# A change to a kernel

A Trainium2 kernel in raw Bass. Each change is traced through the code before it is run; then its result is given, and at the end why.

## The inputs

From the reference program:

~~~python
D_MODEL = 2048
BATCH = 1
SEQ = 256
DEPTH = 1
EPS = 1e-6
HEAD_DIM = 128
GLA_HEADS = 4
GLA_DK = 64
GLA_DV = 128
GLA_GATE_RANK = 16
GLA_TAU = 16.0
GLA_CHUNK = 64
DIL_HEADS = 12
DIL_PATTERNS = ((128, 1), (512, 4), (2048, 16))
ROPE_THETA = 500000.0
ROPE_DIM = HEAD_DIM // 4
MASK_VALUE = -1e30
PEER_HEADS = 8
PEER_NKEYS = 128
PEER_NEXPERTS = PEER_NKEYS * PEER_NKEYS
PEER_QDIM = 256
PEER_TOPK = 16
PEER_TOKEN_BLOCK = 128
GLA_QK_W = GLA_HEADS * GLA_DK
GLA_V_W = GLA_HEADS * GLA_DV
DIL_W = DIL_HEADS * HEAD_DIM
MIX_W = GLA_V_W + DIL_W
IN_SPLITS = (GLA_QK_W, GLA_QK_W, GLA_V_W, GLA_GATE_RANK, GLA_GATE_RANK, GLA_V_W, DIL_W, DIL_W, DIL_W)
IN_W = sum(IN_SPLITS)
MEM_LEN = 256
MIX_W_2 = D_MODEL
LRU_W = MIX_W_2 // 4
LRU_BLOCKS = 4
LRU_CONV = 4
LRU_C = 8.0
ML_W = 3 * MIX_W_2 // 8
ML_HEADS = 4
ML_DH = ML_W // ML_HEADS
ML_QKV_BLOCK = 4
ML_CONV = 4
ML_CHUNK = 128
MO_W = MIX_W_2 - LRU_W - ML_W
MO_HEADS = 6
MO_DH = MO_W // MO_HEADS
MOBA_BLOCK = 256
XA_DH = 128
def setup_inputs(seed=0):
    out = dict(first_inputs(seed))
    for name, value in second_inputs(seed + 1).items():
        if name != "x":
            out[name + "_2"] = value
    return out
def setup_inputs(seed=0):
    import zlib
    import numpy as np
    out = dict(_drawn_inputs(seed))
    spreads = {}
    factors = {'gla_bias_f': 2.737,
     'gla_out_g': 3.418,
     'q_norm_g': 5.546,
     'k_norm_g': 5.154,
     'mix_norm_g_2': 2.759,
     'lru_conv_b_2': 2.798,
     'lru_ba_2': 23.104,
     'lru_bx_2': 8.0,
     'ml_conv_b_2': 5.744,
     'ml_bi_2': 64.0,
     'ml_norm_g_2': 8.0,
     'xa_norm_g_2': 8.0,
     'mem_norm_g_2': 8.0,
     'final_norm_g_2': 7.48}
    for name, (base, spread) in spreads.items():
        noise = np.random.default_rng([zlib.crc32(name.encode()), seed]).standard_normal(out[name].shape)
        drawn = base * np.exp(spread * noise) if base else spread * noise
        out[name] = jnp.asarray(drawn.astype(out[name].dtype))
    for name, factor in factors.items():
        out[name] = (out[name] * factor).astype(out[name].dtype)
    return out
~~~

## The kernel

This version passes the check below. Parts that the changes do not touch are left out, as marked.

~~~python
import math
from contextlib import ExitStack
import numpy as np
import concourse.bass as bass
from concourse import mybir
F32 = mybir.dt.float32
F32R = mybir.dt.float32r
U32 = mybir.dt.uint32
I32 = mybir.dt.int32
ALU = mybir.AluOpType
ACT = mybir.ActivationFunctionType
AX = mybir.AxisListType
P = 128
D = 2048
T = 256
NT = T // P
KC = D // P
EPS = 1e-6
LN_EPS = 1e-5
NEG = -1e30
GLA_H, GLA_DK, GLA_DV, GLA_RANK, GLA_CHUNK, GLA_TAU = 4, 64, 128, 16, 64, 16.0
DIL_H, HD = 12, 128
# ... lines 23 to 25 left out
PEER_H, PEER_K, PEER_TOP = 8, 128, 16
LRU_W, ML_W, MO_W = 512, 768, 768
ML_H, ML_DH, ML_C = 4, 192, P
MLC = ML_W // ML_C
MO_H, XA_H = 6, 4
# ... lines 31 to 65 left out
    return np.ascontiguousarray(b.reshape(MO_H, NT, P, T).transpose(2, 0, 1, 3), dtype=np.float32).reshape(P, -1)
def pack(parts):
    at, n = {}, 0
    for name, a in parts.items():
        at[name] = (n, a.shape[1])
        n += a.shape[1]
    return np.ascontiguousarray(np.concatenate(list(parts.values()), axis=1)), at
def shaped(ap, *dims):
    if len(dims) == 1:
        return ap
    names = "abcd"[:len(dims)]
    return ap.rearrange(f"p ({' '.join(names)}) -> p {' '.join(names)}", **dict(zip(names, dims)))
GATE_M = 72
class Area:
    def __init__(self, *aps):
        self.aps = list(aps)
        self.used = [0] * len(aps)
    def take(self, *dims, parts=P):
        n = int(np.prod(dims))
        for i, ap in enumerate(self.aps):
            if self.used[i] + n <= ap.shape[1]:
                at = self.used[i]
                self.used[i] += n
                return shaped(ap[0:parts, at:at + n], *dims)
        raise ValueError(f"no room for {dims}")
class Chain:
    def __init__(self, eng, sem, count=0):
        self.eng, self.sem, self.count = eng, sem, count
# ... lines 94 to 97 left out
class Program:
    def __init__(self, nc, ctx, ins, out, where):
        self.nc, self.ctx, self.ins, self.out, self.where = nc, ctx, ins, out, where
        self.chunks = self.used = self.groups = 0
# ... lines 102 to 108 left out
        self.act_t = self.sb("act_t", KC * T)
        self.act_r = self.rounded("act_r", KC * T)
        self.mix_t = self.sb("mix_t", KC * T)
        self.mix_r = self.rounded("mix_r", KC * T)
        self.mem_kv = self.sb("mem_kv", 2 * XA_H * T)
        self.mem_kv_r = self.rounded("mem_kv_r", 2 * XA_H * T)
        self.h = self.sb("h", 13312)
        self.h_r = self.rounded("h_r", 13312)
        self.const = self.sb("const", n_const)
        self.sums = self.sb("sums", NT * 4 + 2)
        self.work = self.sb("work", 6144)
        self.work_r = self.rounded("work_r", 6144)
        self.banks = [ctx.enter_context(nc.psum_tensor(f"bank{i}", [P, 512], F32)) for i in range(8)]
        self.x3 = shaped(self.x[:, :], NT, D)
        self.act3 = shaped(self.act_t[:, :], KC, T)
        self.mix3 = shaped(self.mix_t[:, :], KC, T)
# ... lines 125 to 128 left out
        self.sums3 = shaped(self.sums[:, 0:NT * 4], NT, 4)
        self.squared, self.square_count = self.lasting_sem("squared"), 0
# ... lines 131 to 135 left out
        self.group_done = self.lasting_sem("group_done")
        self.group_out = {False: self.lasting_sem("group_out"), True: self.lasting_sem("group_added")}
    def sb(self, name, n):
        return self.ctx.enter_context(self.nc.sbuf_tensor(name, [P, n], F32))
    def rounded(self, name, n):
        return self.nc.alloc_sbuf_tensor_at(name, [P, n], F32R, offset=self.nc.sbuf_base - 4 * n)
    def lasting_sem(self, name):
        return self.ctx.enter_context(self.nc.semaphore(name))
    def sem(self, name):
        self.stage_sems.append(self.nc.alloc_semaphore(name=name))
        return self.stage_sems[-1]
    def recycle(self):
# ... lines 148 to 151 left out
            def _(pool):
                for a in starts:
                    b = a
                    while b in nums:
                        b += 1
                    pool.sem_clear(range(a, b))
        for s in self.stage_sems:
            self.nc.release_semaphore(s)
        self.stage_sems = []
# ... lines 161 to 166 stand in the diff
DEEP = 2
SLOTS = 16 // DEEP
PER_TICK = 4 // DEEP
AHEAD = 3
class Job:
    def __init__(self, w, kind, dest, act, m=P, keep=None, add=False, deep=None):
        self.w, self.kind, self.dest, self.act, self.m, self.add = w, kind, dest, act, m, add
        self.keep = keep or m
        self.blocks, _, _, self.cols = w.shape
        self.groups = self.cols // m if kind == "feat" else NT
# ... lines 177 to 182 stand in the diff
        return [(self, b, s) for b in range(self.blocks) for s in range(self.chunks)]
    def in_pairs(self):
        return [(self, b + e, s) for b in range(0, self.blocks, 2) for s in range(self.chunks) for e in range(2)]
class Chunk:
    def __init__(self, job, b, s):
        self.job, self.b, self.s = job, b, s
        self.opening, self.completing = s == 0, s == job.chunks - 1
        self.needs = []
class Stream:
    def __init__(self, k, order, banks=range(8), late_banks=None):
        self.k, self.chunks, self.taken, self.started = k, [], {}, 0
        open_blocks, turn = {}, 0
        for job, b, s in order:
# ... lines 196 to 218 left out
    def out(self, job, b):
        return self.taken[(id(job), b)]
    def at(self, job, b, s=0):
        return next(p for p, c in enumerate(self.chunks) if c.job is job and c.b == b and c.s == s)
    def load(self, sp, p):
        c = self.chunks[p]
        if c.load_wait is not None:
            sp.wait_ge(*c.load_wait)
        src = c.job.w[0] if c.job.kind == "fold" else c.job.w[c.b]
        deep = c.job.deep
        at = deep * (c.b * c.job.chunks + c.s if c.job.kind == "fold" else c.s)
        dst = shaped(self.k.pieces[:, c.slot, 0:deep * c.job.cols], deep, c.job.cols)
        sp.dma_start(dst, src[:, at:at + deep, :]).then_inc(self.k.loaded[c.slot], 16)
        self.started = p + 1
    def start(self, sp):
        for p in range(min(SLOTS, len(self.chunks))):
            self.load(sp, p)
class Beside:
    def __init__(self):
        self.load, self.scalar, self.vector, self.tensor, self.pool = [], [], [], [], []
    def runner(self, eng, programs):
        tasks = [[0, program(eng)] for program in programs]
        def at(tick):
            for task in tasks:
                while task[0] <= tick:
                    task[0] = next(task[1], math.inf)
# ... lines 245 to 251 stand in the diff
    beside = beside or Beside()
    chunks = stream.chunks
    act_high, act_low = k.sem(name + "_act_high"), k.sem(name + "_act_low")
    plain = lambda ap: ap.bitcast(F32)
    def high(c):
        return k.pieces_r[:, SLOTS + c.slot, 0:c.job.deep * c.job.cols]
    def low(c):
# ... lines 259 to 266 left out
    def split_high(act, n):
        src, hi, lo = splits[n]
        act.activation(hi, src, ACT.Copy).then_inc(act_high, 1)
    def split_low(dve, n):
        src, hi, lo = splits[n]
        dve.wait_ge(act_high, n + 1)
        dve.tensor_tensor(lo, src, plain(hi), ALU.subtract).then_inc(act_low, 1)
    def take_out(eng, c):
        job = c.job
        for g, i in enumerate(c.banks):
            eng.wait_ge(k.group_done, c.before + g + 1)
            if job.add:
                dst = job.dest(c.b, g)
                eng.tensor_tensor(dst, k.banks[i][:, 0:job.cols], dst, ALU.add).then_inc(k.group_out[True], 1)
            else:
                src = k.banks[i][0:job.keep, 0:T] if job.kind == "feat" else k.banks[i][:, 0:job.cols]
                eng.activation(job.dest(c.b, g), src, ACT.Copy).then_inc(k.group_out[False], 1)
    def squares(act, c):
        for g in range(NT):
            act.wait_ge(k.group_out[True], c.added_before + g + 1)
            k.square_count += 1
            act.activation(junk[:, g, c.b, :], c.job.dest(c.b, g), ACT.Square, accum_out=k.sums3[:, g, c.b:c.b + 1]).then_inc(k.squared, 1)
    def taken_at(p):
# ... lines 290 to 297 stand in the diff
            at, rest = beside.runner(sp, beside.load)
            for p in range(len(chunks)):
                at_tick(at, p - AHEAD * PER_TICK)
                if p >= stream.started:
                    stream.load(sp, p)
            rest(len(chunks) // PER_TICK - AHEAD)
            if upcoming is not None:
                upcoming.start(sp)
        if beside.pool:
            @block.gpsimd
            def _(pool):
                at, rest = beside.runner(pool, beside.pool)
                rest(0)
        @block.scalar
        def _(act):
            at, rest = beside.runner(act, beside.scalar)
            for p in range(len(chunks) + AHEAD * PER_TICK):
                at_tick(at, p - AHEAD * PER_TICK)
                if p == len(chunks) and chunks[-1].job.add:
                    k.load_sqrt(act)
# ... lines 318 to 326 stand in the diff
                    act.wait_ge(k.loaded[c.slot], 16 * (c.n // SLOTS + 1))
                    act.activation(high(c), raw(c), ACT.Copy).then_inc(k.weights_high, 1)
# ... lines 329 to 382 left out
def normalise(k, name, src3, gain, dst3, load=None, upcoming=None, late=None, summed=False):
    nc = k.nc
    xs = shaped(k.mix_t[:, :], NT, D)
    area = Area(k.work[:, :])
    ms, sd, rstd = area.take(NT), area.take(NT), area.take(NT)
    squared, meaned, rooted = k.sem(name + "_squared"), k.sem(name + "_meaned"), k.sem(name + "_rooted")
    inverted, scaled, turned = k.sem(name + "_inverted"), k.sem(name + "_scaled"), k.sem(name + "_turned")
    own_squared, scaled_act = k.sem(name + "_own_squared"), k.sem(name + "_scaled_act")
    out_act, out_dve, arrived = k.sem(name + "_out_act"), k.sem(name + "_out_dve"), k.sem(name + "_arrived")
# ... lines 392 to 394 left out
        def _(sp):
            if load is not None:
                load(sp, arrived)
            if upcoming is not None:
                upcoming.start(sp)
            if late is not None:
                late(sp)
# ... lines 402 to 458 left out
        area = Area(h[:, NT * H_W + T:])
# ... lines 460 to 463 left out
        self.top, self.den = area.take(DIL_H, NT), area.take(2, DIL_H, NT)
        area = Area(x[:, :])
# ... lines 466 to 468 left out
        self.up, self.bias = k.mem_kv[0:32, 0:512], k.mem_kv[:, 512:1024]
        area = Area(w[:, :])
        self.keep = area.take(2, NT, GLA_H, P)
        self.q_t, self.k_t = area.take(2, 2, T), area.take(2, 2, T)
        self.state = area.take(2, 2, 3, P)
        self.out_g = area.take(512)
        self.turned = shaped(w[:, 0:2048], 2 * DIL_G, T)
        self.s_sb, self.p_sb, self.pt_sb = (shaped(w[:, at:at + 1024], 2, NT, T) for at in (2048, 3072, 4096))
        self.gla_hi = shaped(k.mem_kv_r[:, 0:GLA_H * T], GLA_H, T)
        self.gla_lo = shaped(k.mem_kv_r[:, GLA_H * T:2 * GLA_H * T], GLA_H, T)
        self.act_hi, self.mix_lo = shaped(k.act_r[:, :], KC, T), shaped(k.mix_r[:, :], KC, T)
def gla_beside(k, mem, beside, gates_in, qk_in, v_in, r_in, name="gla"):
    ins, B = k.ins, dict(zip(range(4, 8), k.banks[4:8]))
    h3, gd_t, up, bias, out_g = mem.h3, mem.gd_t, mem.up, mem.bias, mem.out_g
    la, tmp, grow, k_end, keep, q_t, k_t = mem.la, mem.tmp, mem.grow, mem.k_end, mem.keep, mem.q_t, mem.k_t
    state, decay, stats = mem.state, mem.decay, mem.stats
    q_in, k_in, y = grow, la, tmp
    S = lambda n: k.sem(f"{name}_{n}")
    arrived, cleared, summed = S("arrived"), S("cleared"), S("summed")
    logits, sized, exped, logged = (S(n) for n in ("logits", "sized", "exped", "logged"))
    la_ready, sums, tails, tails_out, exp_done, dec_done, q_done, k_done, ke_done = (S(n) for n in (
        "la_ready", "sums", "tails", "tails_out", "exp_done", "dec_done", "q_done", "k_done", "ke_done"))
    q_turned, q_out, k_turned, k_out, scores, kept, incs, states, o_done, o_sq, o_ms, o_sd, y_done, silu_done, y_turned, y_high, y_low = (
        S(n) for n in ("q_turned", "q_out", "k_turned", "k_out", "scores", "kept", "incs", "states", "o_done",
                       "o_sq", "o_ms", "o_sd", "y_done", "silu_done", "y_turned", "y_high", "y_low"))
# ... lines 494 to 500 left out
    def load(sp):
        yield 0
        sp.dma_start(up, ins["gla_up"]).then_inc(arrived, 16)
        sp.dma_start(bias, ins["gla_rows"][:, 0:512]).then_inc(arrived, 16)
        sp.dma_start(out_g, ins["gla_rows"][:, 512:1024]).then_inc(arrived, 16)
# ... lines 506 to 533 left out
        for bank, src, turned in ((4, q_in, q_turned), (6, k_in, k_turned)):
# ... lines 535 to 726 left out
DIL_G = 4
# ... lines 728 to 731 left out
def rotate_beside(k, mem, beside, blocks_in, name="rotate"):
    h3, gains, ss, sd, rs, rot = mem.h3, mem.gains, mem.qk_ss, mem.qk_sd, mem.qk_rs, mem.rot
    arrived, squared, meaned, rooted, rotated = (k.sem(f"{name}_{n}") for n in ("arrived", "squared", "meaned", "rooted", "rotated"))
    cos, sin = k.c("cos", NT, HALF), k.c("sin", NT, HALF)
    at = lambda n: (H_QD, H_KD)[n % 2] + n // 2 * 512
    def load(sp):
        yield 0
        sp.dma_start(gains, shaped(k.ins["qk_gain"], 2, HD)).then_inc(arrived, 16)
    def scalar(act):
        for n, tick in enumerate(QK_TICKS):
            yield tick
            act.wait_ge(*blocks_in[n])
            for i in range(QK_HEADS):
                t, j = divmod(i, DIL_G)
                act.activation(mem.qk_junk[:, i, :], h3[:, t, at(n) + j * HD:at(n) + (j + 1) * HD], ACT.Square,
                               accum_out=ss[:, n, i:i + 1]).then_inc(squared, 1)
            act.wait_ge(meaned, n + 1)
            act.activation(sd[:, n, :], rs[:, n, :], ACT.Sqrt).then_inc(rooted, 1)
    def vector(dve):
        step = Chain(dve, k.sem(f"{name}_own"))
        for n, tick in enumerate(QK_TICKS):
# ... lines 753 to 778 left out
def dilated_beside(k, mem, beside, rotated, v_in, gla_low, in_ended, name="dilated"):
    B = dict(zip(range(4, 8), k.banks[4:8]))
    h3, turned_t, s_sb, p_sb, pt_sb, top, den = mem.h3, mem.turned, mem.s_sb, mem.p_sb, mem.pt_sb, mem.top, mem.den
    logc = k.c("logc")
    S = lambda n: k.sem(f"{name}_{n}")
    qk_turned, qk_taken, scored, biased, topped, exped, inverted, divided, turned, taken, mixed, stored, high, low = (S(n) for n in (
        "qk_turned", "qk_taken", "scored", "biased", "topped", "exped", "inverted", "divided", "turned", "taken", "mixed",
        "stored", "high", "low"))
    flat = lambda ap: ap.rearrange("p a b -> p (a b)")
    at = lambda n: (H_QD, H_KD)[n % 2] + n // 2 * 512
# ... lines 789 to 795 left out
        for n, tick in enumerate(DIL_TURN):
# ... lines 797 to 809 left out
        for n, tick in enumerate(DIL_TURN):
# ... lines 811 to 818 left out
        for h, tick in enumerate(DIL_TICKS):
# ... lines 820 to 829 left out
        for h, tick in enumerate(DIL_TICKS):
# ... lines 831 to 839 left out
        for h, tick in enumerate(DIL_TICKS):
# ... lines 841 to 851 left out
        for h, tick in enumerate(DIL_TICKS):
# ... lines 853 to 860 left out
        for h, tick in enumerate(DIL_TICKS):
# ... lines 862 to 869 left out
        for h, tick in enumerate(DIL_TICKS):
# ... lines 871 to 897 left out
    def scalar_exp(act):
        for h, tick in enumerate(DIL_TICKS):
# ... lines 900 to 903 left out
            for t in range(NT):
                act.activation(p_sb[:, h % 2, t, :], s_sb[:, h % 2, t, :], ACT.Exp, bias=top[:, h, t:t + 1],
                               accum_out=den[:, 0, h, t:t + 1]).then_inc(exped, 1)
    def scalar_take(act):
        for h, tick in enumerate(DIL_TICKS):
# ... lines 909 to 917 left out
def first_block(k, split_act, from_act, residual):
    ins = k.ins
    mem = FirstMemory(k)
# ... lines 921 to 924 left out
    def mixed(s, n):
        at = slice(n * s, n * s + n)
        return (mem.gla_hi[:, at, :], mem.gla_lo[:, at, :]) if at.start < GLA_H else (mem.act_hi[:, at, :], mem.mix_lo[:, at, :])
    out1 = Job(ins["w_out"], "tok", residual, mixed, add=True)
    order = [c for job in (gates, gla, dil) for c in job.in_order()] + out1.in_pairs()
    stream = Stream(k, order, banks=range(4), late_banks={(id(out1), 2): (4, 5), (id(out1), 3): (6, 7)})
# ... lines 931 to 936 left out
    squared, rotated = rotate_beside(k, mem, beside, [stream.out(dil, 3 * g + c) for g in range(DIL_H // DIL_G) for c in range(2)])
    last = stream.chunks[stream.at(dil, dil.blocks - 1, dil.chunks - 1)]
    low, stored = dilated_beside(k, mem, beside, rotated, [stream.out(dil, 3 * g + 2) for g in range(DIL_H // DIL_G)], gla_low,
# ... lines 940 to 942 left out
    keys_in, gain_in = k.sem("keys_in"), k.sem("gain_in")
    def load(sp):
# ... lines 945 to 947 left out
        sp.dma_start(k.x3, ins["x"].rearrange("(t p) d -> p t d", p=P)).then_inc(x_back, 16)
        yield 56
        sp.wait_ge(stored, DIL_H)
# ... lines 951 to 954 left out
        sp.dma_start(k.h[:, 10240:12288], ins["norm2_row"]).then_inc(gain_in, 16)
        yield 60
        load_query(sp, k, 1, query_in)
    beside.load.append(load)
    for s, need in ((0, (gla_low, NT)), (2, (low, 1)), (4, (low, 2)), (6, (stored, DIL_H - 2)), (7, (stored, DIL_H))):
        stream.chunks[stream.at(out1, 0, s)].needs = [need]
# ... lines 961 to 1059 stand in the diff
    w = k.ins["w_query"][head] if head < PEER_H else k.ins["xa_wkv"][head - PEER_H]
    sp.dma_start(shaped(k.h[:, (head % 2) * 4096:(head % 2 + 1) * 4096], KC, 2 * PEER_K), w) \
      .then_inc(loaded[head % 2], 16)
def peer(k, query_in, keys_in, gain_in, name="peer"):
    nc, ins, B = k.nc, k.ins, k.banks
    UNITS, K, DEPTH = NT * PEER_H, PEER_TOP, 4
    wq = shaped(k.h[:, 0:8192], 2, KC, 2 * PEER_K)
    keys = shaped(k.h[:, 8192:10240], 2 * PEER_H, PEER_K)
    gain = k.h[:, 10240:12288]
    q_t = shaped(k.h[:, 12288:13312], 2, 2, T)
# ... lines 1070 to 1089 left out
    top = area.take(2, 2, K)
# ... lines 1091 to 1097 left out
    low, total, inv = area.take(2, 1), area.take(2, 1), area.take(2, 1)
    dots = area.take(2, K)
    gelu = area.take(2, K)
    S = lambda n: k.sem(f"{name}_{n}")
    query_done, query_out, scored, stored, staged_done = S("query_done"), S("query_out"), S("scored"), S("stored"), S("staged")
# ... lines 1103 to 1105 left out
    mem_in, mem_squared, mem_meaned, mem_rooted, mem_own, mem_scaled, mem_turned, mem_out = (S(n) for n in (
# ... lines 1107 to 1110 left out
        def _(sp):
            for head in range(2, PEER_H):
                sp.wait_ge(query_done, head - 1)
                load_query(sp, k, head, query_in)
            sp.wait_ge(scored, PEER_H)
            sp.wait_ge(gained, NT)
            sp.dma_start(mem, ins["mem"].rearrange("(t p) d -> p t d", p=P)).then_inc(mem_in, 16)
            for head in range(KV0, KV1):
                sp.wait_ge(query_done, head - 1)
                load_query(sp, k, head, query_in)
# ... lines 1121 to 1139 left out
            def score(head, p):
                pe.wait_ge(query_out, head + 1)
                if head >= 2:
                    pe.wait_ge(stored, head - 1)
                for t in range(NT):
                    for c in range(2):
                        m = pe.matmul(B[6 + p][:, (t * 2 + c) * PEER_K:(t * 2 + c + 1) * PEER_K],
                                      q_t[:, p, c, t * P:(t + 1) * P], keys[:, 2 * head + c, :], start=True, stop=True)
                m.then_inc(scored, 1)
# ... lines 1149 to 1222 left out
            def gate(n, p):
                act.wait_ge(selected, n + 1)
                act.activation(e_best[:, p, :], best[:, p, :], ACT.Exp, bias=low[:, p, :], accum_out=total[:, p, :]).then_inc(gated, 1)
# ... lines 1226 to 1381 left out
S_LRU_Z, S_LRU_X, S_SPARE, S_ML_U, S_MO_Q, S_MO_K, S_MO_Z, S_ML_OZ, S_MO_V = 0, 1024, 2048, 2560, 4096, 5632, 7168, 8704, 11776
# ... lines 1383 to 1458 left out
    def load(sp):
        yield 0
        sp.dma_start(par, ins["lru_cols"]).then_inc(arrived, 16)
        sp.dma_start(wa, ins["lru_wa"]).then_inc(arrived, 16)
        sp.dma_start(wx, ins["lru_wx"]).then_inc(arrived, 16)
# ... lines 1464 to 1503 left out
    def tensor(pe):
        yield 9
        pe.wait_ge(conv_done, 2)
        pe.wait_ge(arrived, 48)
        pe.wait_ge(sums_out, 1)
        for c in range(CH):
            for g, w in enumerate((wa, wx)):
                m = pe.matmul(B[c][:, g * T:(g + 1) * T], w[:, c, :], xc[:, c, :], start=True, stop=True)
            m.then_inc(gates_in, 1)
# ... lines 1513 to 1570 left out
    def load(sp):
        yield 0
        sp.dma_start(mem.ml_cols, ins["ml_cols"]).then_inc(arrived, 16)
        sp.dma_start(blk_w, ins["ml_qkv"]).then_inc(arrived, 16)
        sp.dma_start(bias, ins["ml_rows"][:, 0:8]).then_inc(arrived, 16)
        yield 18
        sp.wait_ge(lru_gates_out, 8)
        sp.dma_start(norm_g, ins["ml_rows"][:, 8:8 + ML_W]).then_inc(norm_in, 16)
# ... lines 1579 to 1901 left out
        def take_q(half):
            for i, (bank, cs) in enumerate(((6, HALVES[half][0:2]), (7, HALVES[half][2:3]))):
                act.wait_ge(q_in, 2 * half + i + 1)
                act.activation(q_t[:, cs[0]:cs[-1] + 1, :].rearrange("p a b -> p (a b)"), B[bank][:, 0:len(cs) * T], ACT.Copy) \
                   .then_inc(q_out, 1)
# ... lines 1907 to 1938 left out
    def scalar(act):
        yield 47
        act.wait_ge(lru_done, 1)
        act.wait_ge(num_free, 3)
        act.activation(mem.lru_hi, mem.lru_z, ACT.Copy).then_inc(high, 1)
    def vector(dve):
        yield 47
        dve.wait_ge(high, 1)
        dve.tensor_tensor(mem.lru_lo, mem.lru_z, mem.lru_hi.bitcast(F32), ALU.subtract).then_inc(low, 1)
# ... lines 1948 to 1952 left out
def moba_beside(k, mem, beside, q_in, k_in, z_in, v_in, ml_done, ml_low, name="moba"):
# ... lines 1954 to 1961 left out
    def load(sp):
        for h in range(MO_H):
            yield 44 + h
            sp.wait_ge(ml_done, NT)
            sp.dma_start(flat(alibi[:, h, :, :]), ins["alibi"][:, h * NT * T:(h + 1) * NT * T]).then_inc(arrived, 16)
# ... lines 1967 to 2033 left out
    def scalar_exp(act):
        for h, tick in enumerate(MOBA_TICKS):
# ... lines 2036 to 2039 left out
            for t in range(NT):
                act.activation(p_sb[:, h % 2, t, :], s_sb[:, h % 2, t, :], ACT.Exp, bias=top[:, h, t:t + 1],
                               accum_out=den[:, 0, h, t:t + 1]).then_inc(exped, 1)
# ... lines 2043 to 2055 left out
    def scalar_split(act):
        for n, (part, tick, heads) in enumerate(((slice(6, 8), 54, 2), (slice(8, 12), 64, 6))):
            yield tick
            act.wait_ge(stored, heads)
            act.activation(mem.rest_hi[:, part, :], q[:, part.start - 6:part.stop - 6, :], ACT.Copy).then_inc(high, 1)
# ... lines 2061 to 2065 left out
def residual_beside(k, beside, away, ml_done, back):
    def load(sp):
        for i in range(8):
            yield 50 + i
            sp.wait_ge(ml_done, NT)
# ... lines 2071 to 2079 stand in the diff
    meaned, rooted, own, done, stored = (k.sem(f"{name}_{n}") for n in ("meaned", "rooted", "own", "done", "stored"))
    parts = [(t, slice(e * D // 2, (e + 1) * D // 2)) for t in range(NT) for e in range(2)]
    with nc.Block() as block:
        @block.sync
        def _(sp):
            for n, (t, cols) in enumerate(parts):
                sp.wait_ge(done, n + 1)
                sp.dma_start(k.out[t * P:(t + 1) * P, cols], y[:, t, cols]).then_inc(stored, 16)
            sp.wait_ge(stored, 16 * len(parts))
        @block.scalar
        def _(act):
            act.wait_ge(meaned, 1)
            act.activation(sd, inv, ACT.Sqrt).then_inc(rooted, 1)
        @block.vector
        def _(dve):
            dve.wait_ge(k.squared, k.square_count)
            dve.tensor_reduce(ms, k.sums3, AX.X, ALU.add).then_inc(own, 1)
            dve.wait_ge(own, 1)
            dve.tensor_scalar(inv, ms, 1.0 / D, EPS, ALU.mult, ALU.add).then_inc(meaned, 1)
            dve.wait_ge(rooted, 1)
            dve.reciprocal(inv, sd).then_inc(own, 1)
            dve.wait_ge(own, 2)
            dve.wait_ge(arrived, 16)
            for t, cols in parts:
                dve.scalar_tensor_tensor(y[:, t, cols], k.x3[:, t, cols], inv[:, t:t + 1], gain[:, cols], ALU.mult, ALU.mult).then_inc(done, 1)
# ... lines 2105 to 2140 stand in the diff
    feat = lambda at: lambda b, g: k.h[:, at(b) + g * T:at(b) + (g + 1) * T]
    gates = Job(ins["w_in_ml_gates"], "feat", lambda b, g: mem.gates_t, from_act, m=GATE_M, keep=8, deep=KC // 2)
    lru = Job(ins["w_in_lru"], "feat", feat(lambda b: (S_LRU_X, S_LRU_Z)[b]), from_act)
# ... lines 2144 to 2147 left out
    def mixed(s, n):
        at = slice(n * s, n * s + n)
        if at.start < 4:
            return mem.lru_hi[:, at, :], mem.lru_lo[:, at, :]
# ... lines 2152 to 2159 stand in the diff
    normalise(k, "norm_mix", k.x3, k.c("mix_g"), k.act3, upcoming=stream,
              late=lambda sp: sp.dma_start(away, k.x[:, :]).then_inc(spilled, 16))
    a_done = k.sem("ml_a_done")
# ... lines 2163 to 2167 left out
                         ml_done, ml_low)
    residual_beside(k, beside, away, ml_done, back)
    for e in range(2):
# ... lines 2171 to 2178 stand in the diff
    kk, n = w.shape
    return np.ascontiguousarray(w.reshape(kk // P, P, n // cols, cols).transpose(2, 1, 0, 3))
def rows(*vectors):
# ... lines 2182 to 2186 left out
def lay_out(i):
# ... lines 2188 to 2197 left out
    a["qk_gain"] = rows(i["q_norm_g"], i["k_norm_g"])
    a["w_out"] = blocks_of(i["w_out"][0], 512)
# ... lines 2200 to 2206 stand in the diff
    cut = lambda *ns: np.concatenate([w[:, at[n]:at[n + 1]] for n in ns], axis=1)
    a["w_in_ml_gates"] = blocks_of(padded(cut(5, 6), GATE_M), GATE_M)
    a["w_in_lru"] = blocks_of(cut(0, 1), 512)
# ... lines 2210 to 2216 left out
    chunks = lambda v: np.asarray(v).reshape(-1, LRU_W // P, P).transpose(2, 1, 0).reshape(P, -1)
# ... lines 2218 to 2238 left out
def kernel(**inputs):
# ... lines 2240 to 2243 left out
    ins = {name: nc.dram_tensor(f"in_{name}_dram", a.shape, mybir.dt.from_np(a.dtype), kind="ExternalInput").ap()
# ... lines 2245 to 2249 left out
~~~

## The check

Each version is built for the chip and then run in the instruction-level simulator with its race detector on. The run must end, and the outputs must be finite and agree with the reference within bounds. A version can fail by a data race, a semaphore race, a deadlock, NaN or inf, wrong values, a read of memory that it has not written, or a refusal by the build. The simulator fills memory that was never written with NaN and refuses most reads of bytes that still belong to an earlier tile.

## Change 1, to the kernel above

~~~diff
--- before.py
+++ after.py
@@ -161,6 +161,9 @@
     def load_sqrt(self, act):
         at = NT * 4
         act.activation(self.sums[:, at:at + 1], self.c("ones")[:, 0:1], ACT.Sqrt)
+    def load_exp(self, act):
+        at = NT * 4 + 1
+        act.activation(self.sums[:, at:at + 1], self.c("ones")[:, 0:1], ACT.Exp)
     def c(self, name, *dims):
         at, n = self.where[name]
         return shaped(self.const[:, at:at + n], *(dims or (n,)))
@@ -177,6 +180,7 @@
         self.deep = deep or DEEP
         self.chunks = KC // self.deep
         self.add_waits = ()
+        self.taken_beside = self.squared_beside = False
         if kind == "fold":
             self.blocks, self.chunks = 4, 4 // self.deep
     def in_order(self):
@@ -245,7 +249,7 @@
         def rest(tick):
             while any(task[0] < math.inf for task in tasks):
                 at(tick)
-                tick += 1
+                tick += 1 / PER_TICK
         return at, rest
 def project(k, stream, name, splits=(), upcoming=None, beside=None, junk=None):
     nc = k.nc
@@ -290,8 +294,7 @@
         last = p - AHEAD * PER_TICK + PER_TICK - 1
         return [chunks[last]] if 0 <= last < len(chunks) and chunks[last].completing else []
     def at_tick(at, p):
-        if p % PER_TICK == 0:
-            at(p // PER_TICK)
+        at(p / PER_TICK)
     with nc.Block() as block:
         @block.sync
         def _(sp):
@@ -318,9 +321,9 @@
                 for n in parts_at(p)[:1]:
                     split_high(act, n)
                 for c in taken_at(p):
-                    if not c.job.add:
+                    if not c.job.add and not c.job.taken_beside:
                         take_out(act, c)
-                    elif junk is not None:
+                    elif c.job.add and not c.job.squared_beside:
                         squares(act, c)
                 if p < len(chunks):
                     c = chunks[p]
@@ -961,99 +964,6 @@
     out1.add_waits = [(x_back, 16)]
     project(k, stream, "in1", split_act, beside=beside, junk=shaped(k.work[:, 1024:5120], NT, 4, 512))
     return query_in, keys_in, gain_in
-def attend(k, name, heads, q_t, k_t, v, bias, scale, out_t, area, gate=None, load=None, loads=0, upcoming=None):
-    nc, B = k.nc, k.banks
-    s_sb = area.take(2, NT, T)
-    p_sb = area.take(2, NT, T)
-    pt_sb = area.take(2, NT, T)
-    top = area.take(heads, NT)
-    den = area.take(2, heads, NT)
-    S = lambda n: k.sem(f"{name}_{n}")
-    scored, biased, topped, exped, divided, turned, taken, mixed, stored, arrived, inverted = (S(n) for n in (
-        "scored", "biased", "topped", "exped", "divided", "turned", "taken", "mixed", "stored", "arrived", "inverted"))
-    with nc.Block() as block:
-        @block.sync
-        def _(sp):
-            if load is not None:
-                load(sp, arrived)
-            if upcoming is not None:
-                upcoming.start(sp)
-        @block.tensor
-        def _(pe):
-            for i in range(heads + 3):
-                if i < heads:
-                    if i >= 2:
-                        pe.wait_ge(biased, i - 1)
-                    for t in range(NT):
-                        m = pe.matmul(B[i % 2][:, t * T:(t + 1) * T], q_t(i)[:, t * P:(t + 1) * P], k_t(i), start=True, stop=True)
-                    m.then_inc(scored, 1)
-                if 2 <= i <= heads + 1:
-                    h = i - 2
-                    pe.wait_ge(divided, 2 * h + 2)
-                    if h >= 2:
-                        pe.wait_ge(taken, h - 1)
-                    for t in range(NT):
-                        for s in range(NT):
-                            m = pe.transpose(B[2 + h % 2][:, s * T + t * P:s * T + (t + 1) * P],
-                                             p_sb[:, h % 2, t, s * P:(s + 1) * P], k.c("ident"))
-                    m.then_inc(turned, 1)
-                if i >= 3:
-                    h = i - 3
-                    pe.wait_ge(taken, h + 1)
-                    if h >= 2:
-                        pe.wait_ge(stored, h - 1)
-                    for s in range(NT):
-                        m = pe.matmul(B[4 + h % 2][:, 0:T], v(h, s), pt_sb[:, h % 2, s, :], start=s == 0, stop=s == NT - 1)
-                    m.then_inc(mixed, 1)
-        @block.vector
-        def _(dve):
-            if load is not None:
-                dve.wait_ge(arrived, 16 * loads)
-            for i in range(heads + 3):
-                if i < heads:
-                    dve.wait_ge(scored, i + 1)
-                    if i >= 2:
-                        dve.wait_ge(exped, 2 * (i - 1))
-                    flat = s_sb[:, i % 2, :, :].rearrange("p a b -> p (a b)")
-                    if bias is None:
-                        dve.tensor_scalar(flat, B[i % 2][:, :], scale, None, ALU.mult).then_inc(biased, 1)
-                    else:
-                        dve.scalar_tensor_tensor(flat, B[i % 2][:, :], scale, bias(i).rearrange("p a b -> p (a b)"),
-                                                 ALU.mult, ALU.add).then_inc(biased, 1)
-                    dve.wait_ge(biased, i + 1)
-                    dve.tensor_reduce(top[:, i, :], s_sb[:, i % 2, :, :], AX.X, ALU.max, negate=True).then_inc(topped, 1)
-                if 1 <= i <= heads:
-                    h = i - 1
-                    dve.wait_ge(exped, 2 * h + 2)
-                    dve.reciprocal(den[:, 1, h, :], den[:, 0, h, :]).then_inc(inverted, 1)
-                    dve.wait_ge(inverted, h + 1)
-                    for t in range(NT):
-                        dve.tensor_scalar(p_sb[:, h % 2, t, :], p_sb[:, h % 2, t, :], den[:, 1, h, t:t + 1], None,
-                                          ALU.mult).then_inc(divided, 1)
-                if i >= 3:
-                    h = i - 3
-                    dve.wait_ge(mixed, h + 1)
-                    if gate is None:
-                        dve.tensor_copy(out_t(h), B[4 + h % 2][:, 0:T]).then_inc(stored, 1)
-                    else:
-                        dve.tensor_tensor(out_t(h), B[4 + h % 2][:, 0:T], gate(h), ALU.mult).then_inc(stored, 1)
-        @block.scalar
-        def _(act):
-            for i in range(heads + 2):
-                if i < heads:
-                    act.wait_ge(topped, i + 1)
-                    if i >= 2:
-                        act.wait_ge(turned, i - 1)
-                    for t in range(NT):
-                        act.activation(p_sb[:, i % 2, t, :], s_sb[:, i % 2, t, :], ACT.Exp, bias=top[:, i, t:t + 1],
-                                       accum_out=den[:, 0, i, t:t + 1]).then_inc(exped, 1)
-                if i >= 2:
-                    h = i - 2
-                    act.wait_ge(turned, h + 1)
-                    if h >= 2:
-                        act.wait_ge(mixed, h - 1)
-                    act.activation(pt_sb[:, h % 2, :, :].rearrange("p a b -> p (a b)"), B[2 + h % 2][:, :], ACT.Copy) \
-                       .then_inc(taken, 1)
 SELECT_AT = (1, 2, 3, 4, 5, 6)
 GATE_AT = 8
 def load_query(sp, k, head, loaded):
@@ -2071,9 +1981,8 @@
             at = slice(i * 512, (i + 1) * 512)
             sp.dma_start(k.x[:, at], away[:, at]).then_inc(back, 16)
     beside.load.append(load)
-def last_norm(k, arrived, name="final"):
+def last_norm(k, gain, arrived, name="final"):
     nc = k.nc
-    gain = k.act_t[:, D:2 * D]
     y = shaped(k.h[:, 0:NT * D], NT, D)
     area = Area(k.work[:, :])
     ms, sd, inv = area.take(NT), area.take(NT), area.take(NT)
@@ -2105,36 +2014,237 @@
 def build(nc, ins, out, where):
     with ExitStack() as ctx:
         k = Program(nc, ctx, ins, out, where)
-        act_hi, act_lo = shaped(k.act_r[:, :], KC, T), shaped(k.act_r[:, :], KC, T)
-        mix_hi, mix_lo = shaped(k.mix_r[:, :], KC, T), shaped(k.mix_r[:, :], KC, T)
+        act_lo = shaped(k.act_r[:, :], KC, T)
+        mix_hi = shaped(k.mix_r[:, :], KC, T)
         from_act = lambda s, n=4: (mix_hi[:, n * s:n * s + n, :], act_lo[:, n * s:n * s + n, :])
-        from_mix = lambda s, n=4: (act_hi[:, n * s:n * s + n, :], mix_lo[:, n * s:n * s + n, :])
         split_act = [(k.act3[:, 4 * s:4 * s + 4, :], *from_act(s, 4)) for s in range(4)]
-        split_mix = [(k.mix3[:, 4 * s:4 * s + 4, :], *from_mix(s, 4)) for s in range(4)]
         residual = lambda b, g: k.x3[:, g, b * 512:(b + 1) * 512]
         query_in, keys_in, gain_in = first_block(k, split_act, from_act, residual)
-        junk = shaped(k.work[:, 1024:5120], NT, 4, 512)
         normalise(k, "norm2", k.x3, k.c("norm2_g"), k.act3, summed=True)
         peer(k, query_in, keys_in, gain_in)
         k.recycle()
-        second_block(k, split_act, from_act, residual)
-        mem_q_job = Job(ins["xa_wq"], "feat", lambda b, g: k.h[:, g * T:(g + 1) * T], from_act)
-        mem_q = Stream(k, mem_q_job.in_order())
-        normalise(k, "norm_xa", k.x3, k.c("xa_g"), k.act3, upcoming=mem_q)
-        column = lambda b, g: k.x3[:, g, b * 512:(b + 1) * 512]
-        mem_out = Stream(k, Job(ins["xa_wo"], "fold", column, from_mix, add=True).in_order())
-        project(k, mem_q, "mem_q", split_act, upcoming=mem_out)
-        attend(k, "memory", XA_H, lambda h: k.h[:, h * T:(h + 1) * T], lambda h: k.mem_kv[:, h * T:(h + 1) * T],
-               lambda h, s: k.mem_kv[:, XA_H * T + s * 512 + h * HD:XA_H * T + s * 512 + (h + 1) * HD], None, HD ** -0.5,
-               lambda h: k.mix3[:, h, :], Area(k.work[:, :]))
-        gain_in = k.sem("final_gain_in")
-        def load_gain(sp):
-            yield 1
-            sp.dma_start(k.act_t[:, D:2 * D], ins["final_row"]).then_inc(gain_in, 16)
-        beside = Beside()
-        beside.load.append(load_gain)
-        project(k, mem_out, "mem_out", split_mix[:1], beside=beside, junk=junk)
-        last_norm(k, gain_in)
+        gain, gain_in = second_block(k, split_act, from_act, residual)
+        last_norm(k, gain, gain_in)
+class MemoryRoom:
+    def __init__(self, k, mem):
+        area = Area(k.h[:, S_SPARE + 64:S_ML_U])
+        self.ms, self.sd, self.scale = (area.take(NT) for _ in range(3))
+        self.top, self.den = area.take(XA_H, NT), area.take(2, XA_H, NT)
+        self.q = shaped(k.h[:, 0:XA_H * T], XA_H, T)
+        self.s_sb, self.p_sb, self.pt_sb = mem.mo_s, mem.mo_p, mem.mo_pt
+        self.junk = shaped(k.h[:, S_MO_Q + MO_H * T:S_MO_Q + MO_H * T + NT * D], NT, 4, 512)
+        self.hi = shaped(k.h_r[:, S_MO_V:S_MO_V + XA_H * T], XA_H, T)
+        self.lo = shaped(k.h_r[:, S_MO_V - XA_H * T - 1024:S_MO_V - 1024], XA_H, T)
+        self.gain = k.work[:, 512:512 + D]
+def memory_beside(k, room, beside, stream, out2, mem_q, mem_out, name="xa"):
+    B = k.banks
+    first = stream.at(mem_q, 0)
+    at = lambda n: (first + n) / PER_TICK
+    x_hi, x_lo = shaped(k.mix_r[:, :], KC, T), shaped(k.act_r[:, :], KC, T)
+    gain = k.c("xa_g")
+    s_sb, p_sb, pt_sb, top, den = room.s_sb, room.p_sb, room.pt_sb, room.top, room.den
+    S = lambda n: k.sem(f"{name}_{n}")
+    x_turned, x_high, x_low, squared, summed, meaned, rooted, inverted, scale_done = (S(n) for n in (
+        "x_turned", "x_high", "x_low", "squared", "summed", "meaned", "rooted", "inverted", "scale_done"))
+    scored, biased, topped, exped, inv_done, divided, turned, taken, mixed, high, low, gain_in = (S(n) for n in (
+        "scored", "biased", "topped", "exped", "inv_done", "divided", "turned", "taken", "mixed", "high", "low", "gain_in"))
+    flat = lambda ap: ap.rearrange("p a b -> p (a b)")
+    ends = [stream.chunks[stream.at(mem_q, h, mem_q.chunks - 1)] for h in range(XA_H)]
+    turn_bank = lambda kc: 4 * (kc // 8) + kc % 8 // 2
+    turn_at = lambda kc: B[turn_bank(kc)][:, kc % 2 * T:(kc % 2 + 1) * T]
+    mix_at = lambda h: B[(5, 7, 7, 6)[h]][:, 0:T]
+    TURN_AT = (-11, -10, 0, 1)
+    def load(sp):
+        yield at(4)
+        last = stream.chunks[stream.at(out2, 3, out2.chunks - 1)]
+        sp.wait_ge(k.group_done, last.before + NT)
+        sp.dma_start(room.gain, k.ins["final_row"]).then_inc(gain_in, 16)
+    def tensor(pe):
+        def turn_x(b):
+            pe.wait_ge(*stream.out(out2, b))
+            for kc in range(4 * b, 4 * b + 4):
+                for t in range(NT):
+                    m = pe.transpose(turn_at(kc)[:, t * P:(t + 1) * P], k.x3[:, t, kc * P:(kc + 1) * P], k.c("ident"))
+                if kc % 2:
+                    m.then_inc(x_turned, 1)
+        def score(h):
+            pe.wait_ge(*stream.out(mem_q, h))
+            if h >= 1:
+                pe.wait_ge(biased, NT * h)
+            for t in range(NT):
+                m = pe.matmul(B[4][:, t * T:(t + 1) * T], room.q[:, h, t * P:(t + 1) * P], k.mem_kv[:, h * T:(h + 1) * T],
+                              start=True, stop=True)
+            m.then_inc(scored, 1)
+        def turn(h):
+            pe.wait_ge(divided, 2 * h + 2)
+            if h >= 1:
+                pe.wait_ge(taken, h)
+            for t in range(NT):
+                for s in range(NT):
+                    m = pe.transpose(B[6][:, s * T + t * P:s * T + (t + 1) * P], p_sb[:, h % 2, t, s * P:(s + 1) * P], k.c("ident"))
+            m.then_inc(turned, 1)
+        def mix(h):
+            pe.wait_ge(taken, h + 1)
+            if h >= 2:
+                pe.wait_ge(low, h - 1)
+            for s in range(NT):
+                v = XA_H * T + s * 512 + h * HD
+                m = pe.matmul(mix_at(h), k.mem_kv[:, v:v + HD], pt_sb[:, h % 2, s, :], start=s == 0, stop=s == NT - 1)
+            m.then_inc(mixed, 1)
+        for b in range(4):
+            yield at(TURN_AT[b])
+            turn_x(b)
+        yield at(4)
+        score(0)
+        yield at(5)
+        score(1)
+        yield at(6)
+        turn(0)
+        yield at(7)
+        mix(0)
+        turn(1)
+        score(2)
+        yield at(8)
+        mix(1)
+        score(3)
+        turn(2)
+        yield at(9)
+        mix(2)
+        yield at(10)
+        turn(3)
+        yield at(11)
+        mix(3)
+    def scalar(act):
+        def high_x(b):
+            for kc in range(4 * b, 4 * b + 4):
+                act.wait_ge(x_turned, kc // 2 + 1)
+                act.activation(x_hi[:, kc, :], turn_at(kc), ACT.Copy, scale=gain[:, kc:kc + 1]).then_inc(x_high, 1)
+        def squares(b):
+            for t in range(NT):
+                act.activation(room.junk[:, t, b, :], out2.dest(b, t), ACT.Square, accum_out=k.sums3[:, t, b:b + 1]).then_inc(squared, 1)
+        def take_q(h):
+            act.wait_ge(k.group_done, ends[h].before + 1)
+            act.activation(room.q[:, h, :], B[ends[h].banks[0]][:, 0:T], ACT.Copy).then_inc(k.group_out[False], 1)
+        def exp(h):
+            act.wait_ge(topped, h + 1)
+            if h >= 2:
+                act.wait_ge(turned, h - 1)
+            for t in range(NT):
+                act.activation(p_sb[:, h % 2, t, :], s_sb[:, h % 2, t, :], ACT.Exp, bias=top[:, h, t:t + 1],
+                               accum_out=den[:, 0, h, t:t + 1]).then_inc(exped, 1)
+        def take(h):
+            act.wait_ge(turned, h + 1)
+            if h >= 2:
+                act.wait_ge(mixed, h - 1)
+            act.activation(flat(pt_sb[:, h % 2, :, :]), B[6][:, :], ACT.Copy).then_inc(taken, 1)
+        def high_out(h):
+            act.wait_ge(mixed, h + 1)
+            act.activation(room.hi[:, h, :], mix_at(h), ACT.Copy).then_inc(high, 1)
+        for b in range(2):
+            yield at(TURN_AT[b])
+            high_x(b)
+            yield at(-8 + b)
+            squares(b)
+        yield at(0)
+        high_x(2)
+        yield at(1)
+        high_x(3)
+        squares(2)
+        squares(3)
+        k.load_sqrt(act)
+        yield at(2)
+        act.wait_ge(meaned, 1)
+        act.activation(room.sd, room.ms, ACT.Sqrt).then_inc(rooted, 1)
+        k.load_exp(act)
+        yield at(3)
+        take_q(0)
+        yield at(4)
+        take_q(1)
+        exp(0)
+        yield at(5)
+        exp(1)
+        yield at(6)
+        take(0)
+        take_q(2)
+        yield at(7)
+        high_out(0)
+        take(1)
+        exp(2)
+        yield at(8)
+        take_q(3)
+        high_out(1)
+        take(2)
+        exp(3)
+        yield at(9)
+        high_out(2)
+        yield at(10)
+        take(3)
+        high_out(3)
+    def vector(dve):
+        def low_x(b):
+            for kc in range(4 * b, 4 * b + 4):
+                dve.wait_ge(x_high, kc // 2 * 2 + 2)
+                dve.scalar_tensor_tensor(x_lo[:, kc, :], turn_at(kc), gain[:, kc:kc + 1], x_hi[:, kc, :].bitcast(F32),
+                                         ALU.mult, ALU.subtract).then_inc(x_low, 1)
+        def score(h):
+            dve.wait_ge(scored, h + 1)
+            if h >= 2:
+                dve.wait_ge(exped, 2 * (h - 1))
+            for t in range(NT):
+                dve.tensor_scalar(s_sb[:, h % 2, t, :], B[4][:, t * T:(t + 1) * T], room.scale[:, t:t + 1], None, ALU.mult) \
+                   .then_inc(biased, 1)
+            dve.wait_ge(biased, NT * (h + 1))
+            dve.tensor_reduce(top[:, h, :], s_sb[:, h % 2, :, :], AX.X, ALU.max, negate=True).then_inc(topped, 1)
+        def divide(h):
+            dve.wait_ge(exped, 2 * h + 2)
+            dve.reciprocal(den[:, 1, h, :], den[:, 0, h, :]).then_inc(inv_done, 1)
+            dve.wait_ge(inv_done, h + 1)
+            for t in range(NT):
+                dve.tensor_scalar(p_sb[:, h % 2, t, :], p_sb[:, h % 2, t, :], den[:, 1, h, t:t + 1], None, ALU.mult) \
+                   .then_inc(divided, 1)
+        def low_out(h):
+            dve.wait_ge(high, h + 1)
+            dve.tensor_tensor(room.lo[:, h, :], mix_at(h), room.hi[:, h, :].bitcast(F32), ALU.subtract).then_inc(low, 1)
+        for b in range(4):
+            yield at(TURN_AT[b])
+            low_x(b)
+        yield at(2)
+        dve.wait_ge(squared, NT * 4)
+        dve.tensor_reduce(room.sd, k.sums3, AX.X, ALU.add).then_inc(summed, 1)
+        dve.wait_ge(summed, 1)
+        dve.tensor_scalar(room.ms, room.sd, 1.0 / D, EPS, ALU.mult, ALU.add).then_inc(meaned, 1)
+        yield at(3)
+        dve.wait_ge(rooted, 1)
+        dve.reciprocal(room.ms, room.sd).then_inc(inverted, 1)
+        dve.wait_ge(inverted, 1)
+        dve.tensor_scalar(room.scale, room.ms, HD ** -0.5, None, ALU.mult).then_inc(scale_done, 1)
+        dve.wait_ge(scale_done, 1)
+        yield at(4)
+        score(0)
+        yield at(5)
+        divide(0)
+        score(1)
+        yield at(6)
+        divide(1)
+        yield at(7)
+        low_out(0)
+        score(2)
+        yield at(8)
+        divide(2)
+        low_out(1)
+        score(3)
+        yield at(9)
+        divide(3)
+        low_out(2)
+        yield at(10)
+        low_out(3)
+    beside.load.append(load)
+    beside.tensor.append(tensor)
+    beside.scalar.append(scalar)
+    beside.vector.append(vector)
+    for n, need in ((0, (x_low, KC // 2)), (2, (x_low, KC)), (8, (low, 2)), (11, (low, 4))):
+        stream.chunks[first + n].needs = [need]
+    return gain_in
 def second_block(k, split_act, from_act, residual):
     ins = k.ins
     mem = SecondMemory(k)
@@ -2152,8 +2262,16 @@
         at = slice(at.start - 4, at.stop - 4)
         return mem.rest_hi[:, at, :], mem.rest_lo[:, at, :]
     out2 = Job(ins["w_out_2"], "tok", residual, mixed, add=True)
+    out2.squared_beside = True
+    room = MemoryRoom(k, mem)
+    mem_q = Job(ins["xa_wq"], "feat", lambda b, g: room.q[:, b, :], from_act, deep=KC // 2)
+    mem_q.taken_beside = True
+    mem_out = Job(ins["xa_wo"], "fold", residual, lambda s, n: (room.hi[:, n * s:n * s + n, :], room.lo[:, n * s:n * s + n, :]), add=True)
     order = [c for job in (gates, lru, ml_u, ml_oz, mo_v, mo) for c in job.in_order()] + out2.in_pairs()
-    stream = Stream(k, order, banks=range(4), late_banks={(id(out2), 2): (4, 5), (id(out2), 3): (6, 7)})
+    order += [(mem_q, h, s) for h, s in ((0, 0), (1, 0), (0, 1), (1, 1), (2, 0), (2, 1), (3, 0), (3, 1))]
+    order += [(mem_out, b, 0) for b in range(3)] + [(mem_out, b, 1) for b in range(3)] + [(mem_out, 3, s) for s in range(2)]
+    stream = Stream(k, order, banks=range(4), late_banks={(id(out2), 2): (4, 5), (id(out2), 3): (6, 7),
+                                                          (id(mem_out), 2): (4, 5), (id(mem_out), 3): (6, 7)})
     away = k.nc.dram_tensor("residual_away", [P, NT * D], F32).ap()
     beside = Beside()
     spilled, back = k.sem("residual_spilled"), k.sem("residual_back")
@@ -2171,8 +2289,10 @@
         for s, needs in enumerate(([(lru_low, 1)], [(ml_low, 2)], [(ml_low, 3), (mo_low, 1)], [(mo_low, 2)])):
             stream.chunks[stream.at(out2, e, s * PER_TICK)].needs = needs
     out2.add_waits = [(back, 16 * 8)]
-    project(k, stream, "in2", split_act, beside=beside)
+    gain_in = memory_beside(k, room, beside, stream, out2, mem_q, mem_out)
+    project(k, stream, "in2", split_act, beside=beside, junk=room.junk)
     k.recycle()
+    return room.gain, gain_in
 def padded(w, n):
     return np.pad(w, ((0, 0), (0, n - w.shape[1])))
 def blocks_of(w, cols):
@@ -2200,7 +2320,7 @@
     a["x"] = i["x"][0]
     a["mem"] = i["mem_2"][0]
     a["xa_wkv"] = np.ascontiguousarray(blocks_of(i["xa_wkv_2"][0], 256)[[0, 2, 1, 3]])
-    a["xa_wq"] = blocks_of(i["xa_wq_2"][0], 512)
+    a["xa_wq"] = blocks_of(i["xa_wq_2"][0], P)
     a["xa_wo"] = np.ascontiguousarray(i["xa_wo_2"][0].reshape(4, P, 4, 512).transpose(1, 2, 0, 3).reshape(1, P, KC, 512))
     w = i["w_in_2"][0]
     at = np.cumsum([0, LRU_W, LRU_W, ML_W, ML_W, ML_W, ML_H, ML_H, MO_W, MO_W, MO_W, MO_W])
~~~

### Trace

1. The hunks in order.
   - `load_exp` writes `sums` column 9.
   - `Job` gains `taken_beside` and `squared_beside`.
   - `rest` steps by half a tick.
   - `at_tick` now calls `at(p / PER_TICK)` for every p.
   - The scalar loop skips takes or squares marked as done beside.
   - `attend` is removed.
   - `last_norm` takes `gain` as an argument.
   - `build` drops the norm_xa, mem_q, memory and mem_out stages and calls `last_norm(k, gain, gain_in)` straight after `second_block`.
   - `MemoryRoom` and `memory_beside` are new. They use regions of `h`, `h_r` and `work`, banks 0-7, and about twenty semaphores made by `k.sem`.
   - `second_block` appends 8 mem_q and 8 mem_out chunks to the stream and returns `room.gain, gain_in` after `k.recycle()`.
   - `xa_wq` is laid out in blocks of 128 columns.

2. Columns and shapes. `sums` has NT*4+2 = 10 columns, so columns 8 and 9 exist. With `deep=KC // 2` = 8 and 128 columns, a mem_q chunk is 1024 wide, the same as 2 × 512. `blocks_of(..., P)` gives (4, 128, 16, 128), and the fold index 2*(2b+s) stays below 16. `room.hi` is h 11776-12800 and `room.lo` is 9728-10752. `room.junk` is 5632-9728, so these three are disjoint. These close.

3. Half ticks. An old integer tick t ran at p = 2t; `at(p / 2)` reaches t at the same p. Half values matter only to the new programs. `rest` still ends, because its tick grows. This closes.

4. Transposes of x. `turn_bank` gives kc 0-7 banks 0-3 and kc 8-15 banks 4-7. Can ACT and DVE read one bank together? DVE waits `x_high >= kc // 2 * 2 + 2`, so both ACT reads of the pair's bank have finished: kc 0 waits 2, kc 7 waits 8, kc 15 waits 16. Banks 4,5 and 6,7 belong to out2 blocks 2 and 3, and `turn_x(2)` and `turn_x(3)` wait on exactly those blocks' `stream.out`. mem_q chunk 0 needs `x_low` 8, so banks 0-3 have been read; chunk 2 needs 16. Which of banks 0-3 out2 block 0 holds is in left-out lines. The same holds for where the second memory's `rest_hi` and `lru_hi` lie against `mix_r` and `act_r`.

5. Squares of out2. `squares(b)` has no wait of its own. It follows `high_x(b)` on ACT, which waited `x_turned`, raised by PE after `stream.out(out2, b)`. The sums are therefore taken after the add. For b = 1 the yields run -11, -8, -10, -7, so `high_x(1)` happens at -8. DVE at -10 waits for it; ACT needs only older PE chunks to get there, so there is no cycle.

6. The statistics. DVE at 2 waits `squared` 8 and raises `meaned`; ACT at 2 waits it, takes the square root and raises `rooted`; DVE at 3 waits that and raises `scale_done`. The later squares of mem_out rewrite `sums3` on ACT after `rooted`, hence after DVE's reduction. This is ordered.

7. Attention counts, first, middle and last head.
   - Head 0: PE at 4 waits `take_q(0)`, issued by ACT at 3. DVE at 4 raises `biased` to 2 and `topped` to 1. ACT raises `exped` to 2, and DVE at 5 raises `divided` to 2. PE at 6 turns, ACT at 6 takes, and PE at 7 mixes.
   - Head 2: `score(2)` waits `biased` 4, `turn(2)` waits `divided` 6, and `mix(2)` waits `taken` 3.
   - Head 3: `take_q(3)` by ACT at 8 needs chunk 7 only. `turn(3)` waits `divided` 8, and `mix(3)` at 11 precedes chunk 11, whose need is `low` 4, provided the tensor loop calls its tick ahead of the chunk as the printed scalar loop does.

8. Bank 7 is used by heads 1 and 2. Is `wait_ge(low, 1)` in `mix(2)` enough while DVE may still be reading head 1? Alone it is not. Chunk 8 carries the need `(low, 2)`, and PE executes chunk 8 before tick 9, where `mix(2)` stands. ACT's read of head 1 precedes `take(2)`, which `mix(2)` waits for. The collision rule for one bank and quadrant stated by the Trainium skill's PSUM page is therefore kept.

9. Handing banks 4-7 to mem_out. Block 2 opens banks 4 and 5 at chunk 10. `turn(3)` at tick 10 waited `divided` 8, which follows DVE's last read of bank 4; bank 5 was read by `low` 2. Block 3 opens banks 6 and 7 at chunk 14, after `low` 4 at chunk 11. These close.

10. The final gain. `load` in `memory_beside` writes `room.gain` with `.then_inc(gain_in, 16)`, after the out2 matmuls are done. Is that count still there when it is used? `gain_in` comes from `S(n)`, which is `k.sem(...)`, and `sem` appends it to `self.stage_sems`. It is not a `lasting_sem`.

11. In `second_block` the order is `gain_in = memory_beside(...)`, then `project(k, stream, "in2", ...)`, then `k.recycle()`, then `return room.gain, gain_in`. The printed part of `recycle` has Pool run `pool.sem_clear(range(a, b))` over runs of numbers, then executes `for s in self.stage_sems: self.nc.release_semaphore(s)` and empties the list. The few left-out lines of `recycle` build `starts` and `nums`; the release loop exempts nothing. So `gain_in` falls from 16 to 0 and its number is given back. In the removed code `gain_in = k.sem("final_gain_in")` was created after that recycle, so the clear did not reach it.

12. Consequence in `last_norm`: DVE runs `dve.wait_ge(arrived, 16)` with `arrived` = the cleared `gain_in`. The only DMA that raises it was issued in `project` and is not issued again. Could a reused number save it? The new semaphores are `meaned`, `rooted`, `own`, `done` and `stored`. Before this wait `meaned` and `rooted` reach 1 and `own` reaches 2. `done` and `stored` rise only after the wait. None can supply 16. DVE stops, SP waits `done` 1 for ever, and no output is stored.

13. Neighbouring suspicion: nothing waits for the gain DMA's completion before the clear. The Trainium skill's DMA page gives the completion semaphore as the ordering that a kernel author has, and nothing waits on it here, so the increment and the clear may be unordered. A detector might name that first. In time the DMA is issued around mem_q chunk 4 on the load queue, and much work follows, so the increments land before the clear and are lost.

14. Weighing. The attention pipeline and its bank handovers hold where printed. The lost count is certain on any ordinary schedule: a wait for 16 on a semaphore that recycling set to zero. The forecast is a hang in the last norm, with a report of the clear against the DMA's increment as the lesser alternative.

Verdict before the run: it deadlocks (chance of passing: 7 in 100).

### Result

The version deadlocked.

~~~text
DeadlockException: Deadlock detected!
simulate(): machine quiescent with 9 timeline(s) still parked — deadlock:
  Core 0: DVE is stuck at I-15904 (TensorScalarPtr, kernel.py:2013): xa_gain_in (Sem197) is 0 and must be >= 16. Everything found on this core that adds to it has run; SP I-11009 (DMACopy, kernel.py:2061) is the last in program order.
  Core 0: PL is stuck at I-15920 (EventSemaphore): barrier_Pool_Activation_PE_DVE_SP_gather (Sem96) is 2 and must be >= 4. DVE I-15915 (Drain, just after kernel.py:2013) would add 1, but comes 5 instructions after I-15904, where DVE is stuck; 1 more instruction would add to it.
  Core 0: SP is stuck at I-15882 (DMACopy, kernel.py:1996): final_done (Sem203) is 0 and must be >= 1. DVE I-15904 (TensorScalarPtr, kernel.py:2013) would add 1, but DVE is stuck at it; 3 more instructions would add to it.
  Core 0: PE is stuck at I-15914 (EventSemaphore): barrier_Pool_Activation_PE_DVE_SP_release (Sem97) is 0 and must be >= 1. PL I-15921 (EventSemaphore) would add 4, but comes 1 instruction after I-15920, where PL is stuck.
  Core 0: ACT is stuck at I-15912 (EventSemaphore, just after kernel.py:2001): barrier_Pool_Activation_PE_DVE_SP_release (Sem97) is 0 and must be >= 1. PL I-15921 (EventSemaphore) would add 
~~~

## Trying a fix

Steps 10 to 12 found this fault. The DVE line shows it: `xa_gain_in` (Sem197) is 0 where `last_norm` needs 16, and SP I-11009, its last adder, has run. PL, SP, PE and ACT queue behind DVE. The semaphore must outlive `recycle`, so `lasting_sem` supplies it.

~~~diff
--- before.py
+++ after.py
@@ -2047,6 +2047,7 @@
     x_turned, x_high, x_low, squared, summed, meaned, rooted, inverted, scale_done = (S(n) for n in (
         "x_turned", "x_high", "x_low", "squared", "summed", "meaned", "rooted", "inverted", "scale_done"))
-    scored, biased, topped, exped, inv_done, divided, turned, taken, mixed, high, low, gain_in = (S(n) for n in (
-        "scored", "biased", "topped", "exped", "inv_done", "divided", "turned", "taken", "mixed", "high", "low", "gain_in"))
+    scored, biased, topped, exped, inv_done, divided, turned, taken, mixed, high, low = (S(n) for n in (
+        "scored", "biased", "topped", "exped", "inv_done", "divided", "turned", "taken", "mixed", "high", "low"))
+    gain_in = k.lasting_sem(f"{name}_gain_in")
     flat = lambda ap: ap.rearrange("p a b -> p (a b)")
     ends = [stream.chunks[stream.at(mem_q, h, mem_q.chunks - 1)] for h in range(XA_H)]
~~~

The semaphore no longer enters `stage_sems`, so the second `recycle` should neither clear nor release it, and DVE finds the 16 of the one gain DMA. The clear doubted in step 13 goes too. The number of semaphores alive before the recycle is unchanged. The remaining risk is what the hang hid: the final product, the output stores and the comparison of values. `y` in `h` and `gain` in `work` do not overlap, so a pass is likely. Chance of passing: 87 in 100.

The patched version passed the check.

The run confirms the forecast: the hang is gone, no second fault showed behind it, and the patched version was not run on a chip. The patch cures the fault, with no added wait and all of the change kept. It gives up one semaphore number, held until the context closes. That `recycle` spares a lasting semaphore rests partly on left-out lines, and the pass agrees. Creating it in `Program.__init__`, beside `group_done`, was not tried; it would hold the number through the first stage as well.

## Why change 1 failed

The deciding rule comes from the code: a semaphore of a stage does not keep its count past that stage's `recycle`, so a count raised before that `recycle` and waited for after it has to live outside `stage_sems`. Before the change, `final_gain_in` was created after `second_block` had recycled, which protected the same wait. A chip would hang too wherever the increments of the gain DMA land before the clear, which comes after much later work; it was not run there.

The trace in hindsight. The forecast was right, and steps 10 to 12 decided it. Recounted, and holding: 10 columns of `sums`, mem_q chunks of 8 × 128 = 1024, `room.hi` at 11776-12800, `room.lo` at 9728-10752, junk at 5632-9728. The result settles step 13's doubt for the failing run: the detector named no unordered increment and clear, and the DMA had run. Step 11 rested in part on left-out lines of `recycle` that build `starts` and `nums`; the zero in the message agrees. Step 4 left the second memory's layout open, and step 7 assumed the tensor loop's order; the deadlock named neither, and the patched version passed with both untouched.

To carry over. When a change moves a semaphore's creation or the instruction that raises it ahead of a recycle that clears stage semaphores, check that every wait on that count also comes before the recycle, or that the semaphore is not among those cleared, especially when the function returns the semaphore to a later stage.
